# A change to a kernel

A Trainium2 kernel in raw Bass. Each change is traced through the code before it is run; then its result is given, and at the end why.

## The inputs

From the reference program:

~~~python
D_MODEL = 1024
BATCH = 1
SEQ = 1024
DEPTH = 2
GRID_W = 64
CTX_LEN = 256
Q_BLOCK = 128
ROPE_BASE = 10000.0
RMS_EPS = 1e-6
LN_EPS = 1e-5
MLA_HEADS = 8
MLA_Q_LORA = 384
MLA_KV_LORA = 256
MLA_NOPE = 64
MLA_ROPE = 32
MLA_V = 64
MLA_QK = MLA_NOPE + MLA_ROPE
MLA_SCALE = MLA_QK ** -0.5
HEAD_DIM = 64
GQA_HEADS = 8
GQA_KV_HEADS = 2
GQA_GROUP = GQA_HEADS // GQA_KV_HEADS
GQA_SCALE = HEAD_DIM ** -0.5
MIX_WIDTH = MLA_HEADS * MLA_V + GQA_HEADS * HEAD_DIM
IN_SPLITS = (MLA_Q_LORA,
             MLA_Q_LORA + MLA_KV_LORA,
             MLA_Q_LORA + MLA_KV_LORA + MLA_ROPE,
             MLA_Q_LORA + MLA_KV_LORA + MLA_ROPE + GQA_HEADS * HEAD_DIM,
             MLA_Q_LORA + MLA_KV_LORA + MLA_ROPE + (GQA_HEADS + GQA_KV_HEADS) * HEAD_DIM)
IN_COLS = MLA_Q_LORA + MLA_KV_LORA + MLA_ROPE + (GQA_HEADS + 2 * GQA_KV_HEADS) * HEAD_DIM
N_GROUPS = 4
EXPERTS_PER_GROUP = 8
N_EXPERTS = N_GROUPS * EXPERTS_PER_GROUP
TOP_K = 2
D_FF_EXPERT = 512
MOE_BLOCK = 128
def setup_inputs(seed: int = 0) -> dict:
    key = jax.random.key(seed)
    ks = jax.random.split(key, 26)
    f32 = jnp.float32
    L, D = DEPTH, D_MODEL
    def nrm(k, shape, scale):
        return jax.random.normal(k, shape, f32) * scale
    return {
        "x": nrm(ks[0], (BATCH, SEQ, D), 1.0),
        "c": nrm(ks[1], (BATCH, D), 1.0),
        "ctx": nrm(ks[2], (BATCH, CTX_LEN, D), 1.0),
        "c_ctx": nrm(ks[3], (D,), 1.0),
        "w_ada": nrm(ks[4], (L, D, 6 * D), D ** -0.5),
        "b_ada": nrm(ks[5], (L, 6 * D), 0.02),
        "w_in": nrm(ks[6], (L, D, IN_COLS), D ** -0.5),
        "g_q_a": 1.0 + nrm(ks[7], (L, MLA_Q_LORA), 0.02),
        "w_q_b": nrm(ks[8], (L, MLA_Q_LORA, MLA_HEADS * MLA_QK), MLA_Q_LORA ** -0.5),
        "g_kv_a": 1.0 + nrm(ks[9], (L, MLA_KV_LORA), 0.02),
        "w_kv_b": nrm(ks[10], (L, MLA_KV_LORA, MLA_HEADS * (MLA_NOPE + MLA_V)), MLA_KV_LORA ** -0.5),
        "g_gqa_q": 1.0 + nrm(ks[11], (L, HEAD_DIM), 0.02),
        "g_gqa_k": 1.0 + nrm(ks[12], (L, HEAD_DIM), 0.02),
        "w_o": nrm(ks[13], (L, MIX_WIDTH, D), MIX_WIDTH ** -0.5 * BETA),
        "ln1_g": 1.0 + nrm(ks[14], (L, D), 0.02),
        "ln1_b": nrm(ks[15], (L, D), 0.02),
        "w_router_grp": nrm(ks[16], (L, D, N_GROUPS), D ** -0.5),
        "b_router_grp": nrm(ks[17], (L, N_GROUPS), 0.01),
        "w_router_exp": nrm(ks[18], (L, D, N_EXPERTS), D ** -0.5),
        "b_router_exp": nrm(ks[19], (L, N_EXPERTS), 0.01),
        "w_gate": nrm(ks[20], (L, N_EXPERTS, D, D_FF_EXPERT), D ** -0.5),
        "w_up": nrm(ks[21], (L, N_EXPERTS, D, D_FF_EXPERT), D ** -0.5),
        "w_down": nrm(ks[22], (L, N_EXPERTS, D_FF_EXPERT, D), D_FF_EXPERT ** -0.5 * BETA),
        "ln2_g": 1.0 + nrm(ks[23], (L, D), 0.02),
        "ln2_b": nrm(ks[24], (L, D), 0.02),
    }
def setup_inputs(seed=0):
    import zlib
    import numpy as np
    out = dict(_drawn_inputs(seed))
    spreads = {}
    factors = {'ctx': 4.284,
     'g_q_a': 8.0,
     'g_kv_a': 8.0,
     'g_gqa_q': 8.0,
     'g_gqa_k': 8.0,
     'b_router_grp': 8.0,
     'b_router_exp': 6.266}
    for name, (base, spread) in spreads.items():
        noise = np.random.default_rng([zlib.crc32(name.encode()), seed]).standard_normal(out[name].shape)
        drawn = base * np.exp(spread * noise) if base else spread * noise
        out[name] = __import__('jax').numpy.asarray(drawn.astype(out[name].dtype))
    for name, factor in factors.items():
        out[name] = (out[name] * factor).astype(out[name].dtype)
    return out
~~~

## The kernel

This version passes the check below. Parts that the changes do not touch are left out, as marked.

~~~python
import numpy as np
import concourse.bass as bass
from concourse import mybir
from contextlib import ExitStack, contextmanager
F32 = mybir.dt.float32
I32 = mybir.dt.int32
F32R = mybir.dt.float32r
ALU = mybir.AluOpType
ACT = mybir.ActivationFunctionType
AX = mybir.AxisListType
P = 128
D = 1024
SEQ = 1024
CTX = 256
DEPTH = 2
KC = D // P
CT = CTX // P
LT = SEQ // P
NT = CT + LT
# ... lines 20 to 24 left out
QK = NOPE + ROPE
MLA_SCALE = QK ** -0.5
H_GQA, H_KV, HD = 8, 2, 64
GQA_SCALE = HD ** -0.5
HEADS = H_MLA + H_GQA
Z_KR = QLORA + KVLORA
Z_G = Z_KR + ROPE
G_ALL = H_GQA + H_KV
Z_V = Z_G + G_ALL * HD
Z_ALL = Z_V + H_KV * HD
NGRP, PER, NE, TOPK, FF = 4, 8, 32, 2, 512
ALPHA = (2.0 * DEPTH) ** 0.25
BIG = 1.0e30
def n_blocks(tiles):
    return (tiles * P * TOPK + NE * (P - 1)) // P
# ... lines 40 to 45 stand in the diff
PK, PIECES = 4, 6
class Early:
    def __init__(self, nc, cx, layer):
        self.nc, self.cx, self.layer = nc, cx, layer
        self.raw_full = [[nc.alloc_semaphore(f"ex_raw_full{u}{p}{layer}") for p in range(PIECES)] for u in range(2)]
        self.first_full = [[nc.alloc_semaphore(f"ex_first_full{u}{p}{layer}") for p in range(PIECES)] for u in range(2)]
        self.x_loaded = [nc.alloc_semaphore(f"ex_x_loaded{u}{layer}") for u in range(2)]
        self.shared = self.right("shared", [P, 2 * 2 * 2 * NT * P])
        at = nc.sbuf_top
        self.keys = nc.alloc_sbuf_tensor_at(f"at_km{layer}", [P, 2, 2, 2, NT * P], F32R, offset=at)
# ... lines 56 to 61 stand in the diff
        self.back = self.right("back", [P, 2 * PIECES - 4, PK, FF])
    def raw(self, u, p):
        n = u * PIECES + p
        return self.front[:, n] if n < 4 else self.back[:, n - 4]
    def semaphores(self):
        return [s for u in range(2) for s in self.raw_full[u] + self.first_full[u]] + self.x_loaded + self.w_loaded
def first_piece(eng, A, early, u, p):
    expert = 0 if u == 0 else NE - 1
# ... lines 70 to 75 stand in the diff
class Chain:
    def __init__(self, eng, sem):
        self.eng, self.sem, self.base, self.n = eng, sem, 0, 0
    def start(self, base):
        self.base, self.n = base, 0
    def step(self, ins):
        ins.then_inc(self.sem, 1)
        self.n += 1
        return self.base + self.n
    def link(self, ins):
        self.eng.wait_ge(self.sem, self.step(ins) + 1)
# ... lines 87 to 90 left out
def semaphores(nc, taken=()):
    got = list(taken)
    def new(name, start=1):
        got.append(nc.alloc_semaphore(name))
        if start:
            nc.sync.sem_inc(got[-1], start)
        return got[-1]
    yield new
    nc.clear_and_free_semaphores(got)
    nc.all_engine_barrier()
def projections(nc, A, S, C, R, layer):
    last_layer = layer == DEPTH - 1
# ... lines 103 to 115 stand in the diff
            return new_semaphore(f"{name}{layer}", start)
        NQ, NKV = H_MLA * QK, H_MLA * (NOPE + VD)
        w_raw = cx.enter_context(nc.sbuf_tensor(f"w_raw{layer}", [P, NS, Z_ALL], F32, side="right"))
        w_lo = nc.alloc_sbuf_tensor_at(f"w_lo{layer}", [P, NS, Z_ALL], F32R, offset=nc.sbuf_top)
        up_raw = cx.enter_context(nc.sbuf_tensor(f"up_raw{layer}", [P, 3 * NQ + 2 * NKV], F32, side="right"))
        up_lo = nc.alloc_sbuf_tensor_at(f"up_lo{layer}", [P, 3 * NQ + 2 * NKV], F32R, offset=nc.sbuf_top)
        hS = cx.enter_context(nc.sbuf_tensor(f"hS{layer}", [P, NS, P], F32, side="right"))
        hL = nc.alloc_sbuf_tensor_at(f"hL{layer}", [P, NS, P], F32R, offset=nc.sbuf_top)
        w_in = sb("w_in", [P, KC - NS, Z_ALL])
        w_hi = sb("w_hi", [P, NS, Z_ALL], F32R)
        up_hi = sb("up_hi", [P, 3 * NQ + 2 * NKV], F32R)
        g_col = sb("g_col", [P, 5]) if first_layer else R["g_col"]
        g_row = sb("g_row", [P, 2, HD])
        mod = sb("mod", [P, 2, 2, KC]) if first_layer else R["mod"]
        modt = sb("modt", [P, NT, 2, KC])
        xt = sb("xt", [P, D])
        hP = sb("hP", [P, KC - NS, P])
        hH = sb("hH", [P, NS, P], F32R)
        z = sb("z", [P, Z_ALL])
# ... lines 135 to 154 left out
        if first_layer:
# ... lines 156 to 179 left out
        w_full, w_hi_done, w_lo_done = [sem(f"w_full{k}_", 0) for k in range(KC)], sem("w_hi_done", 0), sem("w_lo_done")
        w_loaded, x_loaded, prep = sem("w_loaded"), sem("x_loaded"), sem("prep", 0)
        x_full, mod0, mod1, hh, hl = sem("x_full"), sem("mod0"), sem("mod1"), sem("hh"), sem("hl")
        z_full, z_act, z_out = sem("z_full"), sem("z_act"), sem("z_out")
        norm_in, eps_added, norm_out, gn_scaled = sem("norm_in"), sem("eps_added"), sem("norm_out"), sem("gn_scaled")
        low_eps, low_out, qa_ready = sem("low_eps"), sem("low_out"), sem("qa_ready")
        qa_full, qa_hi, qa_lo = sem("qa_full"), sem("qa_hi"), sem("qa_lo")
        up_full, up_act, up_v, up_split, up_ready = sem("up_full"), sem("up_act"), sem("up_v"), sem("up_split", 0), sem("up_ready", 0)
        heads_full, hi_done, lo_done, q_stored, v_stored = sem("heads_full"), sem("hi_done"), sem("lo_done"), sem("q_stored"), sem("v_stored")
        modt_ready, modt_done, t_loaded = sem("modt_ready"), sem("modt_done"), sem("t_loaded")
        dve_step, act_step = sem("dve_step"), sem("act_step")
        block = cx.enter_context(nc.Block())
        PRE, STEPS = 1, 16
        NST = 7
        NPREP = 64 if first_layer else 32
        def up_cols(k):
            return slice(k * NQ, (k + 1) * NQ) if k < 3 else slice(3 * NQ + (k - 3) * NKV, 3 * NQ + (k - 2) * NKV)
        def ad_piece(step, q):
            at = step * AD_N
            w = A["w_ada"][at // (6 * D)].rearrange("(p a) n -> p a n", a=KC)
            return w[:, q * AD_K:(q + 1) * AD_K, at % (6 * D):at % (6 * D) + AD_N]
        @block.sync
        def _(sp):
            def put_v(t):
                sp.dma_start(S["v_s"].rearrange("(t p) n -> t p n", p=P)[bass.ds(t, 1)]
                             .rearrange("a p n -> p (a n)"), v[:, :]).then_inc(v_stored, 16)
            def put_k(t):
                sp.dma_start(S["k_n"][:, :, :, bass.ds(t * P, P)], T[0][:, :, :, :].bitcast(F32)).then_inc(q_stored, 16)
            def put_q(t):
# ... lines 209 to 212 left out
                    sp.dma_start(S["q_r"][half, bass.ds(t, 1)].rearrange("a p x h n -> p (a x) h n"),
                                 T[2][half * 2 * ROPE:(half + 1) * 2 * ROPE, :, 0:2, :].bitcast(F32)).then_inc(q_stored, 16)
                sp.dma_start(S["k_g"][:, :, bass.ds(t * P, P)], T[2][:, :, 2, :].bitcast(F32)).then_inc(q_stored, 16)
            def put_gq(t):
                sp.dma_start(S["q_g"][bass.ds(t, 1)].rearrange("a p x h n -> p (a x) h n"), T[3][:, :, :, :].bitcast(F32)).then_inc(q_stored, 16)
            def load_rope(t):
                sp.dma_start(rope_mla[:, :, :], C["dram"]["rope_mla"][:, bass.ds(t, 1)].rearrange("p a b n -> p (a b) n")).then_inc(t_loaded, 16)
                sp.dma_start(rope_gqa[:, :, :], C["dram"]["rope_gqa"][:, bass.ds(t, 1)].rearrange("p a b n -> p (a b) n")).then_inc(t_loaded, 16)
            if first_layer:
                sp.wait_ge(ad_full[0], 32)
            else:
# ... lines 224 to 233 stand in the diff
            with sp.Fori(1, NT) as t:
                sp.wait_ge(lo_done, 4 * t + 1)
                load_rope(t)
                put_v(t - 1)
                put_k(t - 1)
                put_q(t - 1)
                put_turned(t - 1)
                put_gq(t - 1)
            if first_layer:
                sp.wait_ge(ad_out, AD_STEPS + 1)
                ada = S["ada"].rearrange("s (i j n) -> s i j n", j=4, n=AD_Q)
# ... lines 245 to 261 left out
        def _(pool):
# ... lines 263 to 269 left out
            if not first_layer:
                pool.dma_start(cy[:, 0, :], S["y_s"].rearrange("(t p k) n -> t p k n", p=P, k=TOPK)[0][:, 0, :]).then_inc(y_loaded, 16)
            if first_layer:
# ... lines 273 to 283 left out
            if first_layer:
# ... lines 285 to 304 left out
            if first_layer:
# ... lines 306 to 331 left out
        def _(act):
            def load_x(t):
                src = A["ctx"][0] if isinstance(t, int) and t < CT else A["x"][0]
                at = t if isinstance(t, int) and t < CT else t - CT
                act.dma_start(xt[:, :], src.rearrange("(t p) n -> t p n", p=P)[bass.ds(at, 1)]
# ... lines 337 to 341 left out
            def first_y(t):
                act.wait_ge(y_loaded, 16 * (t + 1))
                nc.scalar.activation(cy[:, 0, :], cy[:, 0, :], ACT.Copy,
# ... lines 345 to 349 left out
            def modulate(t):
                act.wait_ge(x_full, 2 * t + 2)
                act.wait_ge(z_full, 3 * t + 1)
                for k in range(4):
                    dst = hP[:, PLAIN.index(k), :] if k in PLAIN else hS[:, SPLIT.index(k), :]
# ... lines 355 to 358 left out
                nc.scalar.activation(hH[:, 0:N0, :], hS[:, 0:N0, :], ACT.Copy).then_inc(hh, 1)
                act.wait_ge(mod1, 4 * t + 5)
                nc.scalar.activation(hH[:, N0:NS, :], hS[:, N0:NS, :], ACT.Copy).then_inc(hh, 1)
            def split_qa(t):
                for b, ks in enumerate((slice(0, 3), slice(3, 5))):
# ... lines 364 to 366 left out
                    nc.scalar.activation(qaH[:, ks, :], up[:, b, 0:n * P].rearrange("p (a n) -> p a n", a=n), ACT.Copy).then_inc(qa_hi, 1)
            def take_z(t, n):
# ... lines 369 to 373 left out
                nc.scalar.activation(z[:, n * ZW:(n + 1) * ZW], zp[:, n, 0:ZW], ACT.Copy).then_inc(z_act, 1)
# ... lines 375 to 381 left out
            def scale_qa(t):
                act.wait_ge(low_out, t + 2)
                nc.scalar.activation(qa[:, 0:3, :].rearrange("p a n -> p (a n)"), z[:, 0:QLORA], ACT.Copy,
                                     scale=rstd[:, 0:1])
                nc.scalar.activation(qa[:, 3:5, :].rearrange("p a n -> p (a n)"), z[:, QLORA:Z_KR], ACT.Copy,
                                     scale=rstd[:, 1:2]).then_inc(qa_ready, 1)
            def take_up(t):
                for n in range(2):
                    act.wait_ge(up_full, 4 * t + n + 2)
                    qq = up[:, n, 0:4 * QK].rearrange("p (h d) -> p h d", h=4)
                    nc.scalar.activation(r_tok[:, 4 * n:4 * n + 4, :], qq[:, :, NOPE:QK], ACT.Copy, scale=MLA_SCALE)
                    nc.scalar.activation(q_tok[:, 4 * n:4 * n + 4, :], qq[:, :, 0:NOPE], ACT.Copy, scale=MLA_SCALE).then_inc(up_act, 1)
                kv = [up[:, n, :].rearrange("p (h d) -> p h d", h=4) for n in range(2)]
                for n in range(2):
                    act.wait_ge(up_full, 4 * t + n + 4)
                    nc.scalar.activation(k_tok[:, 4 * n:4 * n + 4, :], kv[n][:, :, 0:NOPE], ACT.Copy).then_inc(up_act, 1)
                act.wait_ge(v_stored, 16 * t + 1)
                act.wait_ge(z_out, t + 2)
                nc.scalar.activation(v[:, 8 * VD:10 * VD], z[:, Z_V:Z_ALL], ACT.Copy)
                for n in range(2):
                    nc.scalar.activation(v[:, 4 * n * VD:(4 * n + 4) * VD].rearrange("p (h d) -> p h d", h=4),
                                         kv[n][:, :, NOPE:NOPE + VD], ACT.Copy).then_inc(up_v, 1)
            def take_heads(t, groups):
                act.wait_ge(q_stored, 16 * NST * t + 1)
# ... lines 406 to 411 stand in the diff
                    act.dma_start(ad_c[:, 1, :], A["c"][0].rearrange("(p a) -> p a", a=KC)).then_inc(ad_small, 16)
                load_x(0)
                act.wait_ge(ad_small, 33)
                act.wait_ge(ad_clear, 2)
                nc.scalar.activation(ad_silu[:, :, 0:2].rearrange("p a s -> p s a"), ad_c[:, :, :], ACT.Silu).then_inc(silu_done, 1)
            else:
                act.dma_start(cy[:, 1, :], S["y_s"].rearrange("(t p k) n -> t p k n", p=P, k=TOPK)[0][:, 1, :]).then_inc(first_y_loaded, 16)
# ... lines 419 to 443 stand in the diff
            else:
                first_y(1)
                load_old(2)
            act.wait_ge(w_loaded, 33)
            act.wait_ge(prep, NPREP)
            for k in range(5):
                nc.scalar.activation(up_hi[:, up_cols(k)], up_raw[:, up_cols(k)], ACT.Copy, scale=g_col[:, k:k + 1]).then_inc(up_split, 1)
            take_z(0, 0)
            take_z(0, 1)
            modulate(1)
            squares(0)
            scale_qa(0)
            def tile(t, first=False, ahead=1):
# ... lines 457 to 459 left out
                if first_layer:
# ... lines 461 to 481 left out
                if not first_layer and ahead > 1:
# ... lines 483 to 491 left out
            if not first_layer:
                act.wait_ge(x_stored, 16 * NT + 1)
        @block.vector
        def _(dve):
# ... lines 496 to 509 left out
            def modulate(t):
                dve.wait_ge(x_full, 2 * t + 3)
                dve.wait_ge(z_full, 3 * t + 1)
                for k in range(4, KC):
                    dst = hP[:, PLAIN.index(k), :] if k in PLAIN else hS[:, SPLIT.index(k), :]
# ... lines 515 to 518 left out
                for b, ks in enumerate((slice(0, N0), slice(N0, NS))):
                    dve.wait_ge(hh, 2 * t + b + 2)
                    nc.vector.tensor_tensor(hL[:, ks, :], hS[:, ks, :], hH[:, ks, :].bitcast(F32), ALU.subtract).then_inc(hl, 1)
            def split_qa(t):
                for b, ks in enumerate((slice(0, 3), slice(3, 5))):
                    dve.wait_ge(qa_hi, 2 * t + b + 2)
                    n = ks.stop - ks.start
                    nc.vector.tensor_tensor(qaL[:, ks, :], up[:, b, 0:n * P].rearrange("p (a n) -> p a n", a=n),
                                            qaH[:, ks, :].bitcast(F32), ALU.subtract).then_inc(qa_lo, 1)
            def take_z(t):
                dve.wait_ge(z_full, 3 * t + 4)
                nc.vector.tensor_copy(z[:, 2 * ZW:Z_ALL], zp[:, 2, 0:ZW]).then_inc(z_out, 1)
# ... lines 531 to 550 left out
            def take_heads(t, groups):
                for g in groups:
                    dve.wait_ge(hi_done, 4 * t + g + 2)
                    nc.vector.tensor_tensor(T[g][:, 1], tp[g % 2][:, :, :], T[g][:, 0].bitcast(F32), ALU.subtract).then_inc(lo_done, 1)
# ... lines 555 to 574 left out
            def center(t):
                dve.wait_ge(mv_ready, t + 2)
                nc.vector.scalar_tensor_tensor(cu[:, :], cu[:, :], cmv[:, 0:1], R["rows"][:, 1, :], ALU.subtract, ALU.mult).then_inc(c_centered, 1)
            def finish(t):
                dve.wait_ge(c_centered, t + 2)
                if not (isinstance(t, int) and t == 0):
                    dve.wait_ge(x_full, 2 * t + 1)
                    dve.wait_ge(x_stored, 16 * t + 1)
                dve.wait_ge(c_rstd, t + 2)
                nc.vector.scalar_tensor_tensor(xt[:, :], cu[:, :], crstd[:, 0:1], late[:, 1, :], ALU.mult, ALU.add).then_inc(x_ready, 1)
            def ad_take(step):
                dve.wait_ge(ad_used, AD_BUF * (step + 1) + 1)
                row = ad_row[:, bass.ds(step, 1), :].rearrange("p a n -> p (a n)")
                nc.vector.tensor_tensor(row, adp[:, 0:AD_Q], row, ALU.add).then_inc(ad_out, 1)
            def split_w(some):
                for i in some:
                    dve.wait_ge(w_hi_done, i + 1)
                    nc.vector.tensor_tensor(w_lo[:, i, :], w_raw[:, i, :], w_hi[:, i, :].bitcast(F32), ALU.subtract).then_inc(w_lo_done, 1)
            if first_layer:
                dve.wait_ge(ad_bias, 64)
                ad_take(0)
                ad_take(1)
                dve.wait_ge(mod_turned, 2)
                for s in range(2):
                    for n in range(2):
                        ins = nc.vector.tensor_copy(mod[:, s, n, :].rearrange("p (j m) -> p j m", m=2),
# ... lines 601 to 606 stand in the diff
                spread_of(0)
                dve.wait_ge(rows_loaded, 16)
                center(0)
                finish(0)
            dve.wait_ge(prep, NPREP)
            dve.wait_ge(modt_ready, 2)
# ... lines 613 to 622 stand in the diff
                spread_of(1)
                center(1)
                finish(1)
                dve.wait_ge(late_gate, 16)
            def fold():
                dve.wait_ge(w_loaded, 33)
                for k in range(5):
                    dve.wait_ge(up_split, k + 1)
                    ins = nc.vector.scalar_tensor_tensor(up_lo[:, up_cols(k)], up_raw[:, up_cols(k)], g_col[:, k:k + 1],
                                                         up_hi[:, up_cols(k)].bitcast(F32), ALU.mult, ALU.subtract)
                ins.then_inc(up_ready, 1)
            fold()
            def behind(t, first=False, combine=None, step=None, following=None):
# ... lines 636 to 641 left out
                if first_layer and first:
# ... lines 643 to 661 left out
            def tile(t, first=False, last=False):
# ... lines 663 to 670 left out
                behind(t - 1, first, None if first_layer or last else t + 1, t + 2 if first_layer else None, t if last else None)
# ... lines 672 to 678 left out
        def _(pe):
            ident = C["ident"]
            def part_x(t, free):
                if first_layer:
# ... lines 683 to 690 left out
            def part_z(t, n, k, w_wait=False):
# ... lines 692 to 697 left out
                if k in PLAIN:
                    i = PLAIN.index(k)
                    if n == 0:
# ... lines 701 to 704 left out
                        if w_wait:
                            pe.wait_ge(w_full[k], 16)
                    ins = nc.tensor.matmul(out, hP[:, i, :], w_in[:, i, cols], start=(k == ORDER[0]), stop=False)
                else:
                    i = SPLIT.index(k)
                    if n == 0:
                        pe.wait_ge(hl, 2 * t + k // 4 + 2)
                        if w_wait:
                            pe.wait_ge(w_lo_done, i + 2)
                    nc.tensor.matmul(out, hH[:, i, :], w_hi[:, i, cols], start=False, stop=False)
                    nc.tensor.matmul(out, hH[:, i, :], w_lo[:, i, cols], start=False, stop=False)
                    ins = nc.tensor.matmul(out, hL[:, i, :], w_hi[:, i, cols], start=False, stop=(k == ORDER[-1]))
                if k == ORDER[-1]:
                    ins.then_inc(z_full, 1)
            def part_qa(t):
                pe.wait_ge(qa_ready, t + 2)
                for b, ks in enumerate(((0, 1, 2), (3, 4))):
                    if not (isinstance(t, int) and t == 0):
                        pe.wait_ge(up_v, 2 * t + b)
                    for n, k in enumerate(ks):
# ... lines 725 to 740 left out
            def part_heads(t, tail=False, between=None):
# ... lines 742 to 745 left out
                for g, job in enumerate(jobs):
# ... lines 747 to 752 left out
                    for j, src in enumerate(job):
# ... lines 754 to 768 left out
            if first_layer:
# ... lines 770 to 782 left out
            def tile(t, first=False, last=False):
# ... lines 784 to 789 left out
                if first_layer:
                    part_ad(2 if first else t + 2)
                for n in range(2):
                    for k in PLAIN:
# ... lines 794 to 799 left out
                for n in range(2):
                    for k in SPLIT:
                        part_z(t, n, k)
                if first_layer and first:
# ... lines 804 to 819 left out
def attention(nc, A, S, C, kept, layer):
    G0 = H_MLA // 2
    first_layer = layer < DEPTH - 1
    U = []
    for pair in range(HEADS // 2):
        if first_layer:
# ... lines 826 to 858 left out
    early = [0, 1] if first_layer else [0]
    begun = [(v, s) for v in early for s in range(2 * U[v][2])] + [(LATENT[1], s) for s in range(2)]
    T_BEFORE = {(v, s): early.index(v) for v in early for s in range(2 * U[v][2])}
    T_BEFORE.update({(LATENT[1], s): len(early) for s in range(2)})
    turns = list(early)
# ... lines 864 to 868 left out
    A_NO = {vs: n for n, vs in enumerate(begun)}
    T_NO = {v: n for n, v in enumerate(turns)}
# ... lines 871 to 884 left out
    with ExitStack() as cx:
        new_semaphore = cx.enter_context(semaphores(nc))
        def sb(n, shape, dt=F32):
            return cx.enter_context(nc.sbuf_tensor(f"at_{n}{layer}", shape, dt))
        def sem(n):
            return new_semaphore(f"at_{n}{layer}", 0)
# ... lines 891 to 941 left out
        def _(sp):
            def set_row(v):
                pair, t0, na, kb, nq = place(v)
                at, x = (QK, 0) if pair < G0 else (HD, 1)
                sp.wait_ge(nm_out, T_NO[v] + 1)
                for n in range(2 * na):
                    sp.dma_start(q[at:at + 1, v % QR, x, n // 2, n % 2, :].bitcast(F32),
# ... lines 949 to 960 left out
            for v in early:
# ... lines 962 to 996 left out
        def _(pe):
# ... lines 998 to 1028 left out
            def scores(u, k):
# ... lines 1030 to 1043 left out
                for h in range(2):
# ... lines 1045 to 1051 left out
                    for m, (kk, qq) in enumerate(passes):
# ... lines 1053 to 1079 left out
            for v in early:
# ... lines 1081 to 1107 left out
        def _(act):
# ... lines 1109 to 1117 left out
            def take_values(u):
# ... lines 1119 to 1122 left out
                nc.scalar.activation(raw[:, u % 2, 0:nq], op[:, 0:nq], ACT.Copy).then_inc(op_taken, 1)
            def take_sums(u):
# ... lines 1125 to 1127 left out
                nc.scalar.activation(den[:, u % 2, 0:n], op[:, 0:n], ACT.Copy).then_inc(den_taken, 1)
            def take_row(v):
# ... lines 1130 to 1134 left out
                nc.scalar.activation(nmT[0:2 * na, n % 2, :], sc[0:2 * na, 1280:1408], ACT.Copy).then_inc(nm_out, 1)
# ... lines 1136 to 1143 left out
            for s in range(2):
                nc.scalar.activation(km[QK:QK + 1, s, 0].rearrange("p h n -> p (h n)"),
                                     ones[QK:QK + 1, :].to_broadcast([1, 2 * NT * P]), ACT.Copy).then_inc(ones_set, 1)
            nc.scalar.activation(kl[HD:HD + 1, :, :].rearrange("p h n -> p (h n)"),
                                 ones[HD:HD + 1, :].to_broadcast([1, H_KV * NT * P]), ACT.Copy).then_inc(ones_set, 1)
            for v in early:
# ... lines 1150 to 1235 left out
def norm_steps(nc, dve, ch, u, stats, mv, rs_wait, gain, bias, out, filler):
# ... lines 1237 to 1241 left out
    ch.link(nc.vector.tensor_scalar(u[:, :], u[:, :], mv[:, 0:1], rstd, ALU.subtract, ALU.mult))
# ... lines 1243 to 1249 left out
def mix_and_route(nc, A, S, C, T, LG, early, layer):
    first = 0 if layer < DEPTH - 1 else CT
# ... lines 1252 to 1258 left out
    with ExitStack() as cx:
        new_semaphore = cx.enter_context(semaphores(nc))
        def sb(n, shape, dt=F32):
            return cx.enter_context(nc.sbuf_tensor(f"mr_{n}_{name}", shape, dt))
        def sem(n):
            return new_semaphore(f"mr_{n}_{name}", 0)
        w_o = early.front[:, :, :, :].rearrange("p a b n -> p (a b n)").rearrange("p (k n) -> p k n", k=KC)
# ... lines 1266 to 1290 left out
        w_loaded, o_loaded = early.w_loaded, [sem(f"o_loaded{b}") for b in range(2)]
# ... lines 1292 to 1303 left out
        def _(sp):
# ... lines 1305 to 1308 left out
            for k, tile in T["tiles"].items():
                sp.dma_start(tile[(slice(None),) * len(tile.shape)], C["dram"][k]).then_inc(T["loaded"], 16)
            for t in range(2, n_tiles):
                sp.wait_ge(ol_done, t - 1)
                load(t)
                if t == 3:
                    sp.wait_ge(wl_done, WP)
                    for p in range(4):
                        first_piece(sp, A, early, 0, p)
# ... lines 1318 to 1338 left out
        def _(act):
            def take_o(t):
# ... lines 1341 to 1343 left out
                nc.scalar.activation(oh[:, t % 2], ot[:, t % 2], ACT.Copy).then_inc(oh_done, 1)
            def take_h(t):
# ... lines 1346 to 1348 left out
                nc.scalar.activation(hT[:, 0:4, :], tp[0][:, :, :], ACT.Copy).then_inc(t_taken, 1)
                act.wait_ge(t_full, 2 * t + 2)
                nc.scalar.activation(hT[:, 4:8, :], tp[1][:, :, :], ACT.Copy).then_inc(t_taken, 1)
# ... lines 1352 to 1358 left out
            for p in range(WP):
                part = slice(p * PW, (p + 1) * PW)
                act.wait_ge(w_loaded[p], 16)
                nc.scalar.activation(wh[:, part, :], w_o[:, part, :], ACT.Copy).then_inc(wh_done, 1)
# ... lines 1363 to 1434 left out
        def _(dve):
            def rest_o(t):
                dve.wait_ge(oh_done, t + 1)
                nc.vector.tensor_tensor(ol[:, t % 2], ot[:, t % 2], oh[:, t % 2].bitcast(F32), ALU.subtract).then_inc(ol_done, 1)
# ... lines 1439 to 1441 left out
            def norm(t):
# ... lines 1443 to 1460 left out
                nc.vector.scalar_tensor_tensor(hs[:, :], u[:, :], mv[:, 0:1], bc[:, stream, 2, :], ALU.subtract, ALU.mult).then_inc(centered, 1)
                if not last:
                    nc.vector.scalar_tensor_tensor(z[:, :], u[:, :], mv[:, 0:1], ln[:, 0, :], ALU.subtract, ALU.mult).then_inc(centered, 1)
# ... lines 1464 to 1471 left out
                if last:
                    nc.vector.scalar_tensor_tensor(z[:, :], u[:, :], mv[:, 0:1], ln[:, 0, :], ALU.subtract, ALU.mult).then_inc(centered, 1)
# ... lines 1474 to 1483 left out
            for p in range(WP):
                dve.wait_ge(wh_done, p + 1)
                part = slice(p * PW, (p + 1) * PW)
                nc.vector.tensor_tensor(wl[:, part, :], w_o[:, part, :], wh[:, part, :].bitcast(F32), ALU.subtract).then_inc(wl_done, 1)
# ... lines 1488 to 1505 left out
def routing(nc, A, S, C, tables, R, early, layer):
    t0 = 0 if layer < DEPTH - 1 else CT
# ... lines 1508 to 1510 left out
    with ExitStack() as cx:
        new_semaphore = cx.enter_context(semaphores(nc))
        def sb(n, shape, dt=F32):
            return cx.enter_context(nc.sbuf_tensor(f"rt_{n}{layer}", shape, dt))
        def sem(n, start=1):
            return new_semaphore(f"rt_{n}{layer}", start)
# ... lines 1517 to 1532 left out
        before = sb("before", [P, nt + 1, NE])
# ... lines 1534 to 1558 left out
        def _(sp):
            sp.sem_inc(begun, 1)
            for p in range(4, PIECES):
                first_piece(sp, A, early, 0, p)
            for p in range(PIECES):
                first_piece(sp, A, early, 1, p)
        @block.gpsimd
        def _(pool):
            nc.gpsimd.memset(early.xb[:, :, :], 0.0).then_inc(x_cleared, 1)
            pool.wait_ge(x_cleared, 1)
            pool.wait_ge(rows_known, 1)
            for u in range(2):
                rows_in(pool, S, R, early, u, u)
# ... lines 1572 to 1589 left out
        def _(dve):
# ... lines 1591 to 1605 left out
            V.tensor_tensor(ex[:, :, :], lg, wide(m[:, :], NGRP), ALU.subtract).then_inc(shifted, 1)
# ... lines 1607 to 1613 left out
            V.tensor_tensor(e2[:, :], m2[:, :], m1[:, :], ALU.subtract).then_inc(shifted, 1)
# ... lines 1615 to 1651 left out
            ch.link(V.tensor_tensor(dest[:, :, :], dest[:, :, :], off[:, :, :], ALU.subtract))
# ... lines 1653 to 1679 left out
def experts(nc, A, S, C, R, early, layer):
    nb = n_blocks(NT if layer < DEPTH - 1 else LT)
# ... lines 1682 to 1685 left out
    FEWEST = TOPK * (NT if layer < DEPTH - 1 else LT)
    with ExitStack() as cx:
        new_semaphore = cx.enter_context(semaphores(nc, early.semaphores()))
        def sb(n, shape, dt=F32):
            return cx.enter_context(nc.sbuf_tensor(f"ex_{n}{layer}", shape, dt))
        def sem(n, start=1):
            return new_semaphore(f"ex_{n}{layer}", start)
        wh = sb("wh", [P, 4, PK, FF], F32R)
        wl = sb("wl", [P, 4, PK, FF], F32R)
        xb, raw_full, x_loaded = early.xb, early.raw_full, early.x_loaded
# ... lines 1696 to 1714 left out
        def made(b, p):
            return p + 1 if isinstance(b, int) and b == 0 else PIECES * b + p - 1
# ... lines 1717 to 1721 left out
        def _(pool):
            def piece(u, b, p):
                w = A["w_gate" if p < 2 else "w_up" if p < 4 else "w_down"]
                w = w.rearrange("l e (r a) n -> (l e r) (a n)", r=2 * P)
                pool.indirect_dma_start(early.raw(u, p).rearrange("p a n -> p (a n)"), None, w,
                                        bass.IndirectOffsetOnAxis(R["wi"][:, p % 2, b:b + 1], 0),
                                        bounds_check=DEPTH * NE * 2 * P - 1, oob_is_err=False).then_inc(raw_full[u][p], 16)
# ... lines 1729 to 1733 left out
            def turn(b):
                u = b % 2
                with pool.If(b < n):
                    pool.wait_ge(x_turned, b + 2)
                    rows_in(pool, S, R, early, u, b + 2)
# ... lines 1739 to 1747 left out
                    if b + 1 >= FEWEST:
                        with pool.If(n < b + 2):
                            for p in (4, 5):
                                pool.wait_ge(lo_done, made(b + 1, p - 4) + LO0)
                                piece(u, b + 2, p)
                            for back in (1, 0):
                                rows_out(b - back)
            for first in range(0, nb, RUN):
                with pool.If(first < n):
                    for b in range(first, min(first + RUN, nb)):
                        turn(b)
        @block.sync
        def _(sp):
            sp.sem_inc(begun, 1)
            n = filled(sp)
# ... lines 1763 to 1769 stand in the diff
                    sp.sem_inc(y_left, 1)
            sp.wait_ge(x_loaded[1], 16)
            c0 = layer * 6 * D + 5 * D
            sp.dma_start(R["rows"][:, 0, :], S["ada"][layer, c0:c0 + D].partition_broadcast(P)).then_inc(R["rows_loaded"], 16)
            sp.dma_start(R["rows"][:, 1, :], A["ln2_g"][layer].partition_broadcast(P)).then_inc(R["rows_loaded"], 16)
            if layer < DEPTH - 1:
                with nc.allow_non_contiguous_dma(reason="a few thousand column entries"):
                    for s in range(2):
                        for k in range(2):
                            o = (layer + 1) * 6 * D + k * D
                            sp.dma_start(R["mod"][:, s, k, :], S["ada"][s, o:o + D].rearrange("(a p) -> p a", p=P)).then_inc(R["rows_loaded"], 16)
                    sp.dma_start(R["g_col"][:, 0:3], A["g_q_a"][layer + 1].rearrange("(a p) -> p a", p=P)).then_inc(R["rows_loaded"], 16)
                    sp.dma_start(R["g_col"][:, 3:5], A["g_kv_a"][layer + 1].rearrange("(a p) -> p a", p=P)).then_inc(R["rows_loaded"], 16)
            for first in range(0, nb, RUN):
                with sp.If(first < n):
# ... lines 1785 to 1787 left out
        def _(pe):
# ... lines 1789 to 1832 left out
            def step(b, i, u, behind=True, end=True):
# ... lines 1834 to 1843 left out
                if end:
                    with pe.If(n < b + 2):
# ... lines 1846 to 1853 left out
            with pe.Fori(1, turns) as i:
                for u in range(2):
                    b = 2 * i + u
                    with pe.If(b < n):
                        step(b, i, u)
        @block.scalar
        def _(act):
            def take_x(b):
                act.wait_ge(x_turned, b + 2)
                nc.scalar.activation(xh[:, :, :], tx[:, :, :], ACT.Copy).then_inc(xh_done, 1)
            def high(q, u, p, loads):
                if isinstance(loads, int) and loads == 1:
                    act.wait_ge(early.first_full[u][p], 16)
                else:
                    act.wait_ge(raw_full[u][p], 16 * (loads - 1))
                nc.scalar.activation(wh[:, q], early.raw(u, p), ACT.Copy).then_inc(hi_done, 1)
            def take_h(b):
                act.wait_ge(h_turned, b + 2)
                nc.scalar.activation(hh[:, :, :], th[:, :, :], ACT.Copy).then_inc(hh_done, 1)
            def out(b, u, m):
                act.wait_ge(y_full, 2 * b + m + 2)
                nc.scalar.activation(y[:, u, m * 512:(m + 1) * 512], yp[:, m * 512:(m + 1) * 512], ACT.Copy).then_inc(y_out, 1)
            def step(b, i, u, behind=True, end=True):
# ... lines 1877 to 1907 left out
                with act.If(b + 1 < n):
                    go_on()
                with act.If(n < b + 2):
# ... lines 1911 to 1929 left out
            with act.Fori(2, turns) as i:
                for u in range(2):
                    b = 2 * i + u
                    with act.If(b < n):
                        step(b, i, u)
        @block.vector
        def _(dve):
            def rest_x(b):
                dve.wait_ge(xh_done, b + 2)
                nc.vector.tensor_tensor(xl[:, :, :], tx[:, :, :], xh[:, :, :].bitcast(F32), ALU.subtract).then_inc(xl_done, 1)
            def rest_h(b):
                dve.wait_ge(hh_done, b + 2)
                nc.vector.tensor_tensor(hl[:, :, :], th[:, :, :], hh[:, :, :].bitcast(F32), ALU.subtract).then_inc(hl_done, 1)
            def low(q, u, p, n_hi):
                dve.wait_ge(hi_done, n_hi + 1)
                nc.vector.tensor_tensor(wl[:, q], early.raw(u, p), wh[:, q].bitcast(F32), ALU.subtract).then_inc(lo_done, 1)
# ... lines 1946 to 1950 left out
            def step(b, u, behind=True, end=True):
# ... lines 1952 to 1966 left out
                with dve.If(b + 1 < n):
                    go_on()
                with dve.If(n < b + 2):
# ... lines 1970 to 1981 left out
            with dve.Fori(1, turns) as i:
                for u in range(2):
                    b = 2 * i + u
                    with dve.If(b < n):
                        step(b, u)
def combine(nc, A, S, C, R, layer, out):
    t0 = CT
    nt = NT - t0
    with ExitStack() as cx:
        new_semaphore = cx.enter_context(semaphores(nc))
        def sb(n, shape):
            return cx.enter_context(nc.sbuf_tensor(f"cb_{n}{layer}", shape, F32))
        def sem(n):
            return new_semaphore(f"cb_{n}{layer}", 0)
# ... lines 1996 to 2042 left out
        def _(act):
# ... lines 2044 to 2049 left out
            for t in range(nt):
                at = t % 3
# ... lines 2052 to 2056 left out
                nc.scalar.activation(junk[:, :], u[:, at, :], ACT.Copy, scale=-1.0 / D, accum_out=mean[:, t % 2:t % 2 + 1]).then_inc(mean_done, 1)
# ... lines 2058 to 2060 left out
                nc.scalar.activation(c[:, at, :], u[:, at, :], ACT.Identity, bias=mean[:, t % 2:t % 2 + 1]).then_inc(centered, 1)
# ... lines 2062 to 2064 left out
                nc.scalar.activation(junk[:, :], c[:, at, :], ACT.Square, scale=D ** -0.5, accum_out=var[:, t % 2:t % 2 + 1]).then_inc(var_ready, 1)
# ... lines 2066 to 2114 left out
def backbone(nc, A, consts, out, stop=None):
    S = {}
    def dram(name, shape):
        S[name] = nc.dram_tensor(name, shape, F32, kind="Internal").ap()
# ... lines 2119 to 2121 left out
    dram("ada", [2, DEPTH * 6 * D])
# ... lines 2123 to 2132 left out
    with ExitStack() as cx:
        C = {k: cx.enter_context(nc.sbuf_tensor(f"c_{k}", list(consts[k].shape), F32)) for k in CONSTS}
        C["dram"] = consts
        R = {"lg": cx.enter_context(nc.sbuf_tensor("logits", [P, NT, NGRP + NE], F32)),
             "wt": cx.enter_context(nc.sbuf_tensor("weights", [P, TOPK, NT], F32)),
             "src": cx.enter_context(nc.sbuf_tensor("row_from", [P, NJ], I32)),
             "dst": cx.enter_context(nc.sbuf_tensor("row_to", [P, NJ], I32)),
             "wi": cx.enter_context(nc.sbuf_tensor("piece_of", [P, 2, NJ], I32)),
             "mod": cx.enter_context(nc.sbuf_tensor("late_mod", [P, 2, 2, KC], F32)),
             "g_col": cx.enter_context(nc.sbuf_tensor("late_g_col", [P, 5], F32)),
             "rows_loaded": cx.enter_context(nc.semaphore("rows_loaded")), "early_rows": 16 * 8, "all_rows": 16 * 10,
             "blk": cx.enter_context(nc.sbuf_tensor("blocks", [P, NJ + 1], I32))}
        loaded = cx.enter_context(nc.semaphore("consts_loaded"))
        tables_loaded = cx.enter_context(nc.semaphore("tables_loaded"))
        with nc.Block() as block:
            @block.sync
            def _(sp):
                for k in CONSTS:
                    n = len(consts[k].shape)
                    at = (slice(None),) * n
                    sp.dma_start(C[k][at], consts[k]).then_inc(loaded, 16)
                sp.wait_ge(loaded, 16 * len(CONSTS))
        lasting = ExitStack()
        for layer in range(DEPTH):
# ... lines 2157 to 2160 left out
            with ExitStack() as lx:
                early = Early(nc, lx, layer)
                attention(nc, A, S, C, early, layer)
                if stop == "attn":
                    return S
                with ExitStack() as tx:
                    tables = {"loaded": tables_loaded, "tiles": {k: tx.enter_context(nc.sbuf_tensor(f"t_{k}{layer}", list(consts[k].shape), F32)) for k in TABLES}}
                    mix_and_route(nc, A, S, C, tables, R["lg"], early, layer)
                    if stop == "mix":
                        return S
                    early.behind()
                    routing(nc, A, S, C, tables, R, early, layer)
                if stop == "route":
# ... lines 2174 to 2179 stand in the diff
_INS = ["x", "c", "ctx", "c_ctx", "w_ada", "b_ada", "w_in", "g_q_a", "w_q_b", "g_kv_a", "w_kv_b", "g_gqa_q", "g_gqa_k",
        "w_o", "ln1_g", "ln1_b", "w_router_grp", "b_router_grp", "w_router_exp", "b_router_exp",
        "w_gate", "w_up", "w_down", "ln2_g", "ln2_b"]
def constants():
    f = np.float32
    i = np.arange(P)
    c = {"ident": np.eye(P, dtype=f), "tri": (i[:, None] < i[None, :]).astype(f), "ones": np.ones((P, P), f),
         "mhalf": np.full((P, 16), -0.5, f)}
    c["eps"] = np.full((P, 16), RMS_EPS, f)
    c["eps"][:, 15] = LN_EPS
    def all_rows(v):
        return np.ascontiguousarray(np.broadcast_to(np.asarray(v, f), (P,) + np.shape(v)))
# ... lines 2192 to 2219 left out
def kernel(**inputs):
# ... lines 2221 to 2223 left out
    arrays, A, consts = {}, {}, {}
    for name in _INS:
        a = np.ascontiguousarray(inputs[name])
        arrays[f"in_{name}"] = a
        A[name] = nc.dram_tensor(f"in_{name}", a.shape, mybir.dt.from_np(a.dtype), kind="ExternalInput").ap()
    for name, a in constants().items():
        arrays[f"const_{name}"] = a
        consts[name] = nc.dram_tensor(f"const_{name}", a.shape, F32, kind="ExternalInput").ap()
# ... lines 2232 to 2235 left out
~~~

## The check

Each version is built for the chip and then run in the instruction-level simulator with its race detector on. The run must end, and the outputs must be finite and agree with the reference within bounds. A version can fail by a data race, a semaphore race, a deadlock, NaN or inf, wrong values, a read of memory that it has not written, or a refusal by the build. The simulator fills memory that was never written with NaN and refuses most reads of bytes that still belong to an earlier tile. The race detector takes semaphore waits and drains, with what follows from them, as order. Queue order serves between TensorE's matmuls and transposes, except in the row-tile case below; on another engine it does not order a compute instruction's write after an earlier compute instruction's read, whatever the distance. It also counts as data races, when nothing orders them, two engines on one PSUM bank and 32-partition quadrant, reads included; two matmuls from different row tiles of one tiling mode into one bank and quadrant; and two Pool instructions in which different Q7 cores both read or both write the same 16 partitions, the cores being counted from each operand's start partition. A wait on an engine's compute instruction covers its earlier compute instructions. Most reads of SBUF or PSUM bytes last written under another tensor's name are refused, padding included.

## Change 1, to the kernel above

~~~diff
--- before.py
+++ after.py
@@ -40,6 +40,10 @@
 AD_N, AD_Q, AD_K, AD_BUF = 1024, 256, 2, 4
 AD_STEPS = DEPTH * 6 * D // AD_N
 NS_FIRST, NS_LATER = 4, 6
+NS_EARLY = 4
+DEAL = (0, 4, 1, 5, 2, 6, 3, 7)
+def split_chunks(ns):
+    return sorted(DEAL[KC - ns:])
 NB = n_blocks(NT)
 NJ = NB + NB % 2 + 2
 FAR = 1 << 20
@@ -56,6 +60,7 @@
         self.front = nc.alloc_sbuf_tensor_at(f"ex_front{layer}", [P, 4, PK, FF], F32, offset=at)
         self.xb = nc.alloc_sbuf_tensor_at(f"ex_xb{layer}", [P, 2, D], F32, offset=at + 4 * 4 * PK * FF)
         self.w_loaded = [nc.alloc_semaphore(f"mr_w_loaded{p}{layer}") for p in range(4)]
+        self.next_loaded = nc.alloc_semaphore(f"ex_next_loaded{layer}")
     def right(self, name, shape):
         return self.cx.enter_context(self.nc.sbuf_tensor(f"ex_{name}{self.layer}", shape, F32, side="right"))
     def behind(self):
@@ -70,6 +75,11 @@
     w = A["w_gate" if p < 2 else "w_up" if p < 4 else "w_down"][early.layer, expert]
     eng.dma_start(early.raw(u, p).rearrange("p a n -> p (a n)"),
                   w.rearrange("(i k a) n -> k i (a n)", i=P, k=2)[p % 2]).then_inc(early.first_full[u][p], 16)
+def next_weights(sp, A, early):
+    w = A["w_in"][early.layer + 1].rearrange("(a p) n -> a p n", p=P)
+    at = early.shared.shape[1] - NS_LATER * Z_ALL
+    for i, k in enumerate(split_chunks(NS_LATER)[:NS_EARLY]):
+        sp.dma_start(early.shared[:, at + i * Z_ALL:at + (i + 1) * Z_ALL], w[k]).then_inc(early.next_loaded, 16)
 def rows_in(pool, S, R, early, u, b):
     pool.indirect_dma_start(early.xb[:, u, :], None, S["h_s"][:, :], bass.IndirectOffsetOnAxis(R["src"][:, b:b + 1], 0),
                             bounds_check=NT * P - 1, oob_is_err=False).then_inc(early.x_loaded[u], 16)
@@ -103,13 +113,13 @@
     first_layer = layer == 0
     ZW = Z_ALL // 3
     NS = NS_FIRST if first_layer else NS_LATER
-    DEAL = (0, 4, 1, 5, 2, 6, 3, 7)
     PLAIN = DEAL[:KC - NS]
-    SPLIT = sorted(DEAL[KC - NS:])
+    SPLIT = split_chunks(NS)
+    HERE = 0 if first_layer else NS_EARLY
     N0 = sum(k < 4 for k in SPLIT)
     ORDER = PLAIN + tuple(SPLIT)
     with ExitStack() as cx:
-        new_semaphore = cx.enter_context(semaphores(nc))
+        new_semaphore = cx.enter_context(semaphores(nc, () if first_layer else (R["next_loaded"],)))
         def sb(name, shape, dt=F32):
             return cx.enter_context(nc.sbuf_tensor(f"{name}{layer}", shape, dt))
         def sem(name, start=1):
@@ -224,10 +234,18 @@
                 sp.wait_ge(old_x, 16)
                 sp.wait_ge(first_y_loaded, 16)
             w = A["w_in"][layer].rearrange("(a p) n -> a p n", p=P)
-            for i, k in enumerate(SPLIT):
-                sp.dma_start(w_raw[:, i, :], w[k]).then_inc(w_full[k], 16)
-            for i, k in enumerate(PLAIN):
-                sp.dma_start(w_in[:, i, :], w[k]).then_inc(w_full[k], 16)
+            def load_split():
+                for i in range(HERE, NS):
+                    sp.dma_start(w_raw[:, i, :], w[SPLIT[i]]).then_inc(w_full[SPLIT[i]], 16)
+            def load_plain():
+                for i, k in enumerate(PLAIN):
+                    sp.dma_start(w_in[:, i, :], w[k]).then_inc(w_full[k], 16)
+            if first_layer:
+                load_split()
+                load_plain()
+            else:
+                load_plain()
+                load_split()
             sp.dma_start(up_raw[:, 0:3 * NQ].rearrange("p (a n) -> p a n", a=3), A["w_q_b"][layer].rearrange("(a p) n -> p a n", p=P)).then_inc(w_loaded, 16)
             sp.dma_start(up_raw[:, 3 * NQ:].rearrange("p (a n) -> p a n", a=2), A["w_kv_b"][layer].rearrange("(a p) n -> p a n", p=P)).then_inc(w_loaded, 16)
             load_rope(0)
@@ -406,6 +424,13 @@
                 for g in groups:
                     act.wait_ge(heads_full, 4 * t + g + 2)
                     nc.scalar.activation(T[g][:, 0], tp[g % 2][:, :, :], ACT.Copy).then_inc(hi_done, 1)
+            def split_w(some):
+                for i in some:
+                    if i < HERE:
+                        act.wait_ge(R["next_loaded"], 16 * HERE)
+                    else:
+                        act.wait_ge(w_full[SPLIT[i]], 16)
+                    nc.scalar.activation(w_hi[:, i, :], w_raw[:, i, :], ACT.Copy).then_inc(w_hi_done, 1)
             if first_layer:
                 with nc.allow_non_contiguous_dma(reason="two vectors in columns"):
                     act.dma_start(ad_c[:, 0, :], A["c_ctx"].rearrange("(p a) -> p a", a=KC)).then_inc(ad_small, 16)
@@ -419,25 +444,23 @@
                 load_old(0)
                 o = (layer - 1) * 6 * D + 5 * D
                 act.dma_start(late[:, 1, :], A["ln2_b"][layer - 1].partition_broadcast(P)).then_inc(rows_loaded, 16)
+                split_w(range(HERE))
                 act.wait_ge(R["rows_loaded"], R["early_rows"])
                 first_y(0)
                 act.dma_start(late[:, 0, :], S["ada"][1, o:o + D].partition_broadcast(P)).then_inc(late_gate, 16)
                 load_old(1)
                 store_x(0)
-            def split_w(some):
-                for i in some:
-                    act.wait_ge(w_full[SPLIT[i]], 16)
-                    nc.scalar.activation(w_hi[:, i, :], w_raw[:, i, :], ACT.Copy).then_inc(w_hi_done, 1)
             if first_layer:
                 act.wait_ge(mod_taken, 2)
             else:
                 act.wait_ge(prep, NPREP)
             nc.scalar.activation(modt[:, 0:CT], mod[:, 0:1].to_broadcast([P, CT, 2, KC]), ACT.Copy)
             nc.scalar.activation(modt[:, CT:NT], mod[:, 1:2].to_broadcast([P, LT, 2, KC]), ACT.Copy).then_inc(modt_ready, 1)
-            split_w((0,))
+            split_w((0,) if first_layer else range(HERE, NS))
             act.wait_ge(modt_done, 2)
             modulate(0)
-            split_w(range(1, NS))
+            if first_layer:
+                split_w(range(1, NS))
             if first_layer:
                 act.wait_ge(x_full, 3)
                 load_x(1)
@@ -601,6 +624,7 @@
                                                     tp[0][:, 2 * n:2 * n + 2, :].rearrange("p m (j s) -> p j m s", j=4)[:, :, :, s])
                 ins.then_inc(mod_taken, 1)
             else:
+                split_w(range(HERE))
                 dve.wait_ge(R["rows_loaded"], R["early_rows"])
                 weigh(0)
                 gated(0)
@@ -613,10 +637,11 @@
             nc.vector.tensor_scalar(modt[:, :, 1, :], modt[:, :, 1, :], 1.0, None, ALU.add).then_inc(modt_done, 1)
             ch.step(nc.vector.tensor_scalar(g_row[:, 0, :], g_row[:, 0, :], GQA_SCALE, None, ALU.mult))
             assert ch.n == PRE
-            split_w((0,))
+            if first_layer:
+                split_w((0,))
             dve.wait_ge(modt_done, 2)
             modulate(0)
-            split_w(range(1, NS))
+            split_w(range(1 if first_layer else HERE, NS))
             if not first_layer:
                 weigh(1)
                 gated(1)
@@ -1763,7 +1788,12 @@
             def turn(b):
                 u = b % 2
                 with sp.If(b < n):
-                    for p in range(PIECES):
+                    for p in range(4):
+                        sp.wait_ge(raw_full[u][p], 16 * (b // 2 + 1))
+                    if u == 0 and b + 2 >= FEWEST and layer < DEPTH - 1:
+                        with sp.If(n < b + 3):
+                            next_weights(sp, A, early)
+                    for p in range(4, PIECES):
                         sp.wait_ge(raw_full[u][p], 16 * (b // 2 + 1))
                     sp.wait_ge(x_loaded[u], 16 * (b // 2 + 2))
                     sp.wait_ge(y_stored[u], 16 * (b // 2 + 1))
@@ -2174,6 +2204,7 @@
                     return S
                 lasting = cx.enter_context(ExitStack())
                 R["rows"] = lasting.enter_context(nc.sbuf_tensor(f"late_rows{layer}", [P, 2, D], F32))
+                R["next_loaded"] = early.next_loaded
                 experts(nc, A, S, C, R, early, layer)
         combine(nc, A, S, C, R, DEPTH - 1, out)
     return S
~~~

### Trace

1. Hunks in order.
- Constants: `NS_EARLY = 4`; `DEAL` moves to module level; `split_chunks(ns)`.
- `Early`: one semaphore per layer, `next_loaded`.
- `next_weights`: four SP DMAs into `early.shared`, +16 each on `next_loaded`.
- `projections` head: `SPLIT` from the function, `HERE` = 0 or 4, `R["next_loaded"]` handed to the clearing context.
- SP weight loads: layer 1 loads `PLAIN` first, then split slots 4 and 5 only.
- ScalarE: `split_w` moved up; slots below `HERE` wait on `R["next_loaded"]`; early call in layer 1.
- VectorE: `split_w(range(HERE))` early in layer 1, the rest later.
- `experts` SP `turn`: waits for pieces 0..3, conditional `next_weights`, then pieces 4..5.
- `backbone`: `R["next_loaded"] = early.next_loaded`.

2. Do the chunk indices agree? `DEAL[2:]` = (1, 5, 2, 6, 3, 7), sorted [1, 2, 3, 5, 6, 7]; `PLAIN` = (0, 4). `next_weights` puts chunks 1, 2, 3, 5 in slots 0..3, and `w_raw[:, i, :]` for i = 0..3 expects `SPLIT[i]` = 1, 2, 3, 5. Slots 4 and 5 get 6 and 7 from `range(HERE, NS)`. The mapping agrees.

3. Where do the bytes land? `Z_V` = 384 + 256 + 32 + 640 = 1312 and `Z_ALL` = 1440. `shared` has 2\*2\*2\*10\*128 = 10240 floats per partition. `at` = 10240 − 6\*1440 = 1600. Slots run 1600..3040, 3040..4480, 4480..5920, 5920..7360. `w_raw1` is [P, 6, 1440], 8640 floats, on the right side. If both tensors end at the top of the right stack, `w_raw1` starts at float 1600 of the old `shared`, so slot i coincides in address. The placement is by address only; the tensors are two separate allocations.

4. Does the write into `shared` hit live expert data? `front` covers floats 0..8192 (four pieces of 2048) and `xb` 8192..10240. Floats 1600..7360 touch only u = 0, p = 0..3. That explains the split of the SP wait loop: `sp.wait_ge(raw_full[u][p], 16 * (b // 2 + 1))` for p in 0..3 precedes the write. For u = 0, load number b//2 + 2 into the buffer is that of block b + 2; the first load counts on `first_full`, so 16\*(b//2 + 1) is exactly that load complete. With b = 20 the wait is 176, eleven later loads. The guard `sp.If(n < b + 3)` says block b + 2 does not exist, so no compute reads it. The Pool waits ahead of pieces 0..3 are left out; the printed ones for pieces 4 and 5 use `lo_done`. No conflict is shown.

5. Does the guard fire exactly once? It needs even b, b < n and n ≤ b + 2, so n = b + 1 or b + 2. For n = 20, b = 18: b + 2 = 20 ≥ `FEWEST` = 2\*10 passes. For n = 21, b = 20. At the top `nb` = (2560 + 4064)//128 = 51, and n = 51 gives b = 50. One even b satisfies it for each n from 20, so four DMAs fire once. `next_loaded` reaches 64, which equals `16 * HERE`.

6. Is the semaphore the right one, and is it cleared safely? `backbone` sets `R["next_loaded"]` to layer 0's before `experts` of layer 0, and layer 1's `projections` reads it before layer 1's assignment. `early.semaphores()` does not list it, so the experts exit does not clear it; the list passed to `semaphores(nc, ...)` clears it after layer 1's projections block. Layer 1's own one is never incremented, because of `layer < DEPTH - 1`. The count is sound even with DMAs still in flight at the layer boundary: the full increment means the data has landed, as the Trainium skill's "DMA: Bandwidth & Descriptors" states, and 64 is all four of them.

7. Can the moved splits deadlock? ScalarE `split_w(range(HERE))` waits on 64, then raises `w_hi_done` to 4. VectorE waits on 1..4 in turn and raises `w_lo_done`. Later ScalarE takes slots 4 and 5 after `w_full[6]` and `w_full[7]`, which SP issues without waiting on ScalarE or VectorE after its two input waits. TensorE waits `w_lo_done` at i + 2 against a start of 1, and `w_full[k]` for `PLAIN` chunks only, which layer 1 still loads. `w_full` of chunks 1, 2, 3, 5 loses its increment, and the `w_full` waits on those chunks go with it in `split_w`. No cycle shows.

8. Who writes the bytes of `w_raw1` slots 0..3 under that name before the first read? ScalarE reads `w_raw[:, i, :]` in `nc.scalar.activation(w_hi[:, i, :], w_raw[:, i, :], ACT.Copy)`. In layer 1 SP writes `w_raw` only for `range(HERE, NS)`, slots 4 and 5. For slots 0..3 the sole writer is `sp.dma_start(early.shared[:, at + i * Z_ALL:at + (i + 1) * Z_ALL], w[k])`, under the tensor `ex_shared0`. `w_raw1` is a different tensor, created by `nc.sbuf_tensor(f"w_raw{layer}", ...)`. The check refuses most reads of bytes last written under another tensor's name. This is the first ScalarE read in layer 1's split, on every schedule.

9. Is there a name that rescues this, as with the other overlays? `keys`, `front` and `xb` are placed over `shared` by `alloc_sbuf_tensor_at`, but each is written and read under its own name: `first_piece` writes `early.raw` and experts reads `early.raw`; `w_o` is a rearranged view of `early.front`. `w_lo` lies over `w_raw`, but VectorE writes `w_lo` before TensorE reads `w_lo`, and its own input is `w_raw`. The new code has no handle shared by writer and reader: one is `early.shared` of layer 0, whose context `lx` has closed, the other a fresh allocation. Nothing printed writes those slots as `w_raw1` first. The suspicion stands.

10. Other places, briefly. VectorE's `w_raw[:, i, :]` read in the early `split_w` has the same fault, later. The operands are legal: SBUF float32 inputs, float32r outputs, ordinary SP DMAs with no cast. No SBUF space is added.

11. Weighing. Indices, counts, guard and waits agree, and no order is seen to be missing. The certain fault is the read of `w_raw1` slots 0..3 in layer 1, whose bytes were last written as `ex_shared0`. The expectation is a refusal at ScalarE's first early split, before any value could be judged. The remaining doubt is whether the simulator treats the same address under a new allocation as a different name.

Verdict before the run: it reads memory that it has not written, or goes out of bounds (chance of passing: 10 in 100).

### Result

The version read memory that it had not written, or went out of bounds.

~~~text
RuntimeError: Attempt to read data for sbuf tensor w_raw1 (id: 152) accessed memory that's potentially conflicting with
  - ex_shared0 (line 65, 
~~~

## Trying a fix

Steps 8 to 10 found it. The message's reader is `w_raw1`; the conflicting owner is `ex_shared0`, whose line 65 is cut off there. Writer and both readers of slots 0..3 need one common handle, so a dedicated overlay tensor at `w_raw1`'s bytes is passed through `R`.

~~~diff
--- before.py
+++ after.py
@@ -62,4 +62,6 @@
         self.w_loaded = [nc.alloc_semaphore(f"mr_w_loaded{p}{layer}") for p in range(4)]
         self.next_loaded = nc.alloc_semaphore(f"ex_next_loaded{layer}")
+        self.next_raw = nc.alloc_sbuf_tensor_at(f"ex_next_raw{layer}", [P, NS_EARLY, Z_ALL], F32,
+                                                offset=at + 4 * (self.shared.shape[1] - NS_LATER * Z_ALL))
     def right(self, name, shape):
         return self.cx.enter_context(self.nc.sbuf_tensor(f"ex_{name}{self.layer}", shape, F32, side="right"))
@@ -78,7 +80,6 @@
 def next_weights(sp, A, early):
     w = A["w_in"][early.layer + 1].rearrange("(a p) n -> a p n", p=P)
-    at = early.shared.shape[1] - NS_LATER * Z_ALL
     for i, k in enumerate(split_chunks(NS_LATER)[:NS_EARLY]):
-        sp.dma_start(early.shared[:, at + i * Z_ALL:at + (i + 1) * Z_ALL], w[k]).then_inc(early.next_loaded, 16)
+        sp.dma_start(early.next_raw[:, i, :], w[k]).then_inc(early.next_loaded, 16)
 def rows_in(pool, S, R, early, u, b):
     pool.indirect_dma_start(early.xb[:, u, :], None, S["h_s"][:, :], bass.IndirectOffsetOnAxis(R["src"][:, b:b + 1], 0),
@@ -128,4 +129,6 @@
         w_raw = cx.enter_context(nc.sbuf_tensor(f"w_raw{layer}", [P, NS, Z_ALL], F32, side="right"))
         w_lo = nc.alloc_sbuf_tensor_at(f"w_lo{layer}", [P, NS, Z_ALL], F32R, offset=nc.sbuf_top)
+        def raw_w(i):
+            return (R["next_raw"] if i < HERE else w_raw)[:, i, :]
         up_raw = cx.enter_context(nc.sbuf_tensor(f"up_raw{layer}", [P, 3 * NQ + 2 * NKV], F32, side="right"))
         up_lo = nc.alloc_sbuf_tensor_at(f"up_lo{layer}", [P, 3 * NQ + 2 * NKV], F32R, offset=nc.sbuf_top)
@@ -431,5 +434,5 @@
                     else:
                         act.wait_ge(w_full[SPLIT[i]], 16)
-                    nc.scalar.activation(w_hi[:, i, :], w_raw[:, i, :], ACT.Copy).then_inc(w_hi_done, 1)
+                    nc.scalar.activation(w_hi[:, i, :], raw_w(i), ACT.Copy).then_inc(w_hi_done, 1)
             if first_layer:
                 with nc.allow_non_contiguous_dma(reason="two vectors in columns"):
@@ -613,5 +616,5 @@
                 for i in some:
                     dve.wait_ge(w_hi_done, i + 1)
-                    nc.vector.tensor_tensor(w_lo[:, i, :], w_raw[:, i, :], w_hi[:, i, :].bitcast(F32), ALU.subtract).then_inc(w_lo_done, 1)
+                    nc.vector.tensor_tensor(w_lo[:, i, :], raw_w(i), w_hi[:, i, :].bitcast(F32), ALU.subtract).then_inc(w_lo_done, 1)
             if first_layer:
                 dve.wait_ge(ad_bias, 64)
@@ -2206,4 +2209,5 @@
                 R["rows"] = lasting.enter_context(nc.sbuf_tensor(f"late_rows{layer}", [P, 2, D], F32))
                 R["next_loaded"] = early.next_loaded
+                R["next_raw"] = early.next_raw
                 experts(nc, A, S, C, R, early, layer)
         combine(nc, A, S, C, R, DEPTH - 1, out)
~~~

The four DMAs now write `ex_next_raw0`, and both engines read slots 0..3 under that name. `w_raw1` still reserves the bytes, so no space is added; `w_lo` still replaces each slot in place. The count of 64 is unchanged. The risk is a fault hidden until now: an unordered access to the expert pieces before the early write, or `w_raw1` not starting at float 1600. Both look unlikely, so a pass is expected. Chance of passing: 82 in 100.

The patched version passed the check.

The run confirms that the shared handle satisfies the check and that the values agree; on a chip it was not run. The patch moves no bytes and adds no wait: it only quiets the check on names and gives up no overlap. Calling the overlay "at `w_raw1`'s bytes" assumes that both right-side tensors end at one top. Neither engine's edit was tested alone. The printed code shows no further place to mend.

## Why change 1 failed

The rule that decides the case is the check's own: most reads of bytes last written under another tensor's name are refused, ScalarE's copy here included. The kernel before the change kept to it, because its SP loop wrote every `SPLIT` slot of `w_raw` itself.

A chip has no tensor names, so it would likely find the right bytes, provided the two tops coincide. Not run on a chip.

The trace in hindsight. Steps 8 and 9 decided it, and both hold. The recount holds: 10240 - 8640 = 1600, 51 blocks at most, 4 DMAs giving 64. Step 4 said openly that the Pool waits for pieces 0 to 3 are left out, and step 3's address match was conditional. The result settles the doubt of step 11, whether a new allocation at the same address counts as another name. VectorE's later read, step 10's second place, goes through `raw_w(i)` in the patched version too. Its reads no longer need `w_raw1` to end where `shared` ended; the writes of `w_lo` and of `w_raw` slots 4 and 5 still rely on it to spare chunks not yet read.

To carry over. When a prefetch fills memory in one phase for a tensor that a later phase allocates over the same address, check that writer and reader go through one handle, since this check refuses most reads of bytes last written under another name.
